# Start-up reordering: input chunks, first weight slab, forget weights and the opening matmuls

A Trainium2 kernel in raw Bass, reviewed for correctness before it was run.

## The reference

~~~python
import jax, jax.numpy as jnp
from jax import lax
import numpy as np
D_MODEL = 2048
BATCH = 1
SEQ = 256
DEPTH = 1
DEC_BATCH = 1
DEC_SEQ = 64
PAST_LEN = 128
CHUNK = 64
N_PAST_CHUNKS = 8
A_REACH = N_PAST_CHUNKS * CHUNK
HEAD_DIM = 128
H_A = 8
H_B = 8
W_A = H_A * HEAD_DIM
W_B = H_B * HEAD_DIM
REL_CLIP = 128
N_REL = 2 * REL_CLIP + 1
D_FF = 4 * D_MODEL
D_PLE = 256
Q_BLOCK = 128
RMS_EPS = 1e-6
D_IN = 3 * W_A + 3 * W_B + H_B + 2 * D_MODEL
SPLITS = [int(s) for s in np.cumsum([W_A, W_A, W_A, W_B, W_B, W_B, H_B, D_MODEL])]
SCALE = HEAD_DIM ** -0.5
NEG = -1e30
kernel_name = 'hybrid_chunkband_fox_stream_step'
def rmsnorm(x, g):
    x32 = x.astype(jnp.float32)
    y = x32 * lax.rsqrt(jnp.mean(x32 * x32, axis=-1, keepdims=True) + RMS_EPS)
    return (y * g.astype(jnp.float32)).astype(x.dtype)
def heads(t, h):
    return t.reshape(t.shape[:-1] + (h, HEAD_DIM))
def mix_inputs(h, g_mix, w_in, b_f):
    n = rmsnorm(h, g_mix)
    u = n @ w_in
    qa, ka, va, qb, kb, vb, fl, ga, gb = jnp.split(u, SPLITS, axis=-1)
    logf = jax.nn.log_sigmoid(fl.astype(jnp.float32) + b_f.astype(jnp.float32))
    return (heads(qa, H_A), heads(ka, H_A), heads(va, H_A),
            heads(qb, H_B), heads(kb, H_B), heads(vb, H_B), logf, ga, gb)
def rel_bias_lookup(table, dist):
    idx = np.clip(dist, -REL_CLIP, REL_CLIP) + REL_CLIP
    return jnp.take(table.astype(jnp.float32), jnp.asarray(idx), axis=1)
def band_attn_prompt(q, k, v, table):
    b, s, h, d = q.shape
    nc = s // CHUNK
    n_off = N_PAST_CHUNKS + 1
    qc = q.reshape(b, nc, CHUNK, h, d)
    pad = jnp.zeros((b, A_REACH, h, d), k.dtype)
    kp = jnp.concatenate([pad, k], axis=1).reshape(b, nc + N_PAST_CHUNKS, CHUNK, h, d)
    vp = jnp.concatenate([pad.astype(v.dtype), v], axis=1).reshape(b, nc + N_PAST_CHUNKS, CHUNK, h, d)
    scores = jnp.concatenate(
        [jnp.einsum('bcihd,bcjhd->bhcij', qc, kp[:, j:j + nc]) for j in range(n_off)],
        axis=-1).astype(jnp.float32) * SCALE
    kk = np.arange(n_off * CHUNK)
    k_chunk = kk // CHUNK - N_PAST_CHUNKS
    k_pos = k_chunk * CHUNK + kk % CHUNK
    q_pos = np.arange(CHUNK)
    bias = rel_bias_lookup(table, q_pos[:, None] - k_pos[None, :])
    valid = (np.arange(nc)[:, None] + k_chunk[None, :]) >= 0
    scores = jnp.where(valid[None, None, :, None, :], scores + bias[:, None], NEG)
    probs = jax.nn.softmax(scores, axis=-1).astype(v.dtype)
    out = sum(jnp.einsum('bhcij,bcjhd->bcihd', probs[..., j * CHUNK:(j + 1) * CHUNK], vp[:, j:j + nc])
              for j in range(n_off))
    return out.reshape(b, s, h, d)
def band_attn_sample(q, k_new, v_new, k_cache, v_cache, table):
    t = q.shape[1]
    L = k_cache.shape[1]
    k = jnp.concatenate([k_cache.astype(k_new.dtype), k_new], axis=1)
    v = jnp.concatenate([v_cache.astype(v_new.dtype), v_new], axis=1)
    scores = jnp.einsum('bqhd,bkhd->bhqk', q, k).astype(jnp.float32) * SCALE
    k_pos = np.concatenate([np.arange(L) - L, np.arange(t)])
    bias = rel_bias_lookup(table, np.arange(t)[:, None] - k_pos[None, :])
    probs = jax.nn.softmax(scores + bias[None], axis=-1).astype(v.dtype)
    out = jnp.einsum('bhqk,bkhd->bqhd', probs, v)
    return out, k[:, -L:], v[:, -L:]
def fox_prompt(q, k, v, logf):
    b, s, h, d = q.shape
    nb = s // Q_BLOCK
    Fk = jnp.cumsum(logf, axis=1).transpose(0, 2, 1)
    qb = q.reshape(b, nb, Q_BLOCK, h, d).transpose(1, 0, 2, 3, 4)
    Fq = Fk.reshape(b, h, nb, Q_BLOCK).transpose(2, 0, 1, 3)
    qpos = jnp.arange(s).reshape(nb, Q_BLOCK)
    kpos = jnp.arange(s)
    def block(args):
        qi, fqi, pi = args
        sc = (jnp.einsum('bqhd,bkhd->bhqk', qi, k).astype(jnp.float32) * SCALE
              + (fqi[..., None] - Fk[:, :, None, :]))
        sc = jnp.where(pi[:, None] >= kpos[None, :], sc, NEG)
        p = jax.nn.softmax(sc, axis=-1).astype(v.dtype)
        return jnp.einsum('bhqk,bkhd->bqhd', p, v)
    out = lax.map(block, (qb, Fq, qpos))
    return out.transpose(1, 0, 2, 3, 4).reshape(b, s, h, d)
def fox_sample(q, k_new, v_new, lf_new, k_cache, v_cache, lf_cache):
    t = q.shape[1]
    L = k_cache.shape[1]
    k = jnp.concatenate([k_cache.astype(k_new.dtype), k_new], axis=1)
    v = jnp.concatenate([v_cache.astype(v_new.dtype), v_new], axis=1)
    lf = jnp.concatenate([lf_cache.astype(jnp.float32), lf_new], axis=1)
    F = jnp.cumsum(lf, axis=1).transpose(0, 2, 1)
    sc = (jnp.einsum('bqhd,bkhd->bhqk', q, k).astype(jnp.float32) * SCALE
          + (F[:, :, L:, None] - F[:, :, None, :]))
    mask = (L + np.arange(t))[:, None] >= np.arange(L + t)[None, :]
    sc = jnp.where(mask[None, None], sc, NEG)
    p = jax.nn.softmax(sc, axis=-1).astype(v.dtype)
    return jnp.einsum('bhqk,bkhd->bqhd', p, v)
def finish_layer(h, oa, ob, ga, gb, ple, w_a_proj, w_b_proj, w_o, g_mlp, w_up, w_down,
                 g_ple, w_ple_gate, w_ple_proj):
    ya = oa.reshape(oa.shape[:2] + (W_A,)) @ w_a_proj
    yb = ob.reshape(ob.shape[:2] + (W_B,)) @ w_b_proj
    m = jax.nn.sigmoid(ga) * ya + jax.nn.sigmoid(gb) * yb
    h = h + m @ w_o
    a = rmsnorm(h, g_mlp) @ w_up
    h = h + jnp.square(jax.nn.relu(a)) @ w_down
    gate = jax.nn.sigmoid(rmsnorm(h, g_ple) @ w_ple_gate)
    return h + (ple.astype(h.dtype) @ w_ple_proj) * gate
def setup_inputs(seed: int = 0) -> dict:
    key = jax.random.key(seed)
    ks = jax.random.split(key, 32)
    f32 = jnp.float32
    la = min(A_REACH, PAST_LEN)
    def nrm(k, shape, scale=1.0):
        return jax.random.normal(k, shape, f32) * scale
    def gain(k, shape):
        return 1.0 + 0.05 * jax.random.normal(k, shape, f32)
    return {
        'x_prompt': nrm(ks[0], (BATCH, SEQ, D_MODEL)),
        'x_sample': nrm(ks[1], (DEC_BATCH, DEC_SEQ, D_MODEL)),
        'p_prompt': nrm(ks[2], (DEPTH, BATCH, SEQ, D_PLE)),
        'p_sample': nrm(ks[3], (DEPTH, DEC_BATCH, DEC_SEQ, D_PLE)),
        'cache_a_k': nrm(ks[4], (DEPTH, DEC_BATCH, la, H_A, HEAD_DIM)),
        'cache_a_v': nrm(ks[5], (DEPTH, DEC_BATCH, la, H_A, HEAD_DIM)),
        'cache_b_k': nrm(ks[6], (DEPTH, DEC_BATCH, PAST_LEN, H_B, HEAD_DIM)),
        'cache_b_v': nrm(ks[7], (DEPTH, DEC_BATCH, PAST_LEN, H_B, HEAD_DIM)),
        'cache_b_logf': jax.nn.log_sigmoid(3.0 + nrm(ks[8], (DEPTH, DEC_BATCH, PAST_LEN, H_B))),
        'g_mix': gain(ks[9], (DEPTH, D_MODEL)),
        'w_in': nrm(ks[10], (DEPTH, D_MODEL, D_IN), D_MODEL ** -0.5),
        'b_f': 3.0 + 0.5 * jax.random.normal(ks[11], (DEPTH, H_B), f32),
        'rel_bias': nrm(ks[12], (DEPTH, H_A, N_REL), 0.1),
        'w_a_proj': nrm(ks[13], (DEPTH, W_A, D_MODEL), W_A ** -0.5),
        'w_b_proj': nrm(ks[14], (DEPTH, W_B, D_MODEL), W_B ** -0.5),
        'w_o': nrm(ks[15], (DEPTH, D_MODEL, D_MODEL), D_MODEL ** -0.5),
        'g_mlp': gain(ks[16], (DEPTH, D_MODEL)),
        'w_up': nrm(ks[17], (DEPTH, D_MODEL, D_FF), D_MODEL ** -0.5),
        'w_down': nrm(ks[18], (DEPTH, D_FF, D_MODEL), D_FF ** -0.5),
        'g_ple': gain(ks[19], (DEPTH, D_MODEL)),
        'w_ple_gate': nrm(ks[20], (DEPTH, D_MODEL, D_MODEL), D_MODEL ** -0.5),
        'w_ple_proj': nrm(ks[21], (DEPTH, D_PLE, D_MODEL), D_PLE ** -0.5),
        'g_final': gain(ks[22], (D_MODEL,)),
    }
def reference(x_prompt, x_sample, p_prompt, p_sample, cache_a_k, cache_a_v, cache_b_k,
              cache_b_v, cache_b_logf, g_mix, w_in, b_f, rel_bias, w_a_proj, w_b_proj, w_o,
              g_mlp, w_up, w_down, g_ple, w_ple_gate, w_ple_proj, g_final):
    sa_kp, sa_vp, sb_kp, sb_vp, sb_lp = [], [], [], [], []
    sa_ks, sa_vs, sb_ks, sb_vs, sb_ls = [], [], [], [], []
    hp, hs = x_prompt, x_sample
    for i in range(DEPTH):
        qa, ka, va, qb, kb, vb, lf, ga, gb = mix_inputs(hp, g_mix[i], w_in[i], b_f[i])
        oa = band_attn_prompt(qa, ka, va, rel_bias[i])
        ob = fox_prompt(qb, kb, vb, lf)
        la = min(A_REACH, hp.shape[1])
        sa_kp.append(ka[:, -la:])
        sa_vp.append(va[:, -la:])
        sb_kp.append(kb)
        sb_vp.append(vb)
        sb_lp.append(lf)
        hp = finish_layer(hp, oa, ob, ga, gb, p_prompt[i], w_a_proj[i], w_b_proj[i], w_o[i],
                          g_mlp[i], w_up[i], w_down[i], g_ple[i], w_ple_gate[i], w_ple_proj[i])
        qa, ka, va, qb, kb, vb, lf, ga, gb = mix_inputs(hs, g_mix[i], w_in[i], b_f[i])
        oa, nka, nva = band_attn_sample(qa, ka, va, cache_a_k[i], cache_a_v[i], rel_bias[i])
        ob = fox_sample(qb, kb, vb, lf, cache_b_k[i], cache_b_v[i], cache_b_logf[i])
        sa_ks.append(nka)
        sa_vs.append(nva)
        sb_ks.append(kb)
        sb_vs.append(vb)
        sb_ls.append(lf)
        hs = finish_layer(hs, oa, ob, ga, gb, p_sample[i], w_a_proj[i], w_b_proj[i], w_o[i],
                          g_mlp[i], w_up[i], w_down[i], g_ple[i], w_ple_gate[i], w_ple_proj[i])
    y_prompt = rmsnorm(hp, g_final)
    y_sample = rmsnorm(hs, g_final)
    return (y_prompt, y_sample,
            jnp.stack(sa_kp), jnp.stack(sa_vp), jnp.stack(sb_kp), jnp.stack(sb_vp), jnp.stack(sb_lp),
            jnp.stack(sa_ks), jnp.stack(sa_vs), jnp.stack(sb_ks), jnp.stack(sb_vs), jnp.stack(sb_ls))
_drawn_inputs = setup_inputs
def setup_inputs(seed=0):
    import zlib
    import numpy as np
    out = dict(_drawn_inputs(seed))
    spreads = {}
    factors = {'cache_b_logf': 20.643, 'rel_bias': 7.67, 'g_ple': 22.38}
    for name, (base, spread) in spreads.items():
        noise = np.random.default_rng([zlib.crc32(name.encode()), seed]).standard_normal(out[name].shape)
        drawn = base * np.exp(spread * noise) if base else spread * noise
        out[name] = __import__('jax').numpy.asarray(drawn.astype(out[name].dtype))
    for name, factor in factors.items():
        out[name] = (out[name] * factor).astype(out[name].dtype)
    return out
~~~

## The kernel before

This version passed the check below.

Parts that the change does not touch are left out, as marked.

~~~python
import numpy as np
import concourse.bass as bass
from concourse import mybir
F32 = mybir.dt.float32
F32R = mybir.dt.float32r
ALU = mybir.AluOpType
ACT = mybir.ActivationFunctionType
AX_X = mybir.AxisListType.X
P = 128
D_MODEL = 2048
HEADS = 8
HD = 128
PAST = 128
NEW = 64
SEQ = 256
TOK = NEW + SEQ
KEYS = PAST + TOK
KB = D_MODEL // P
D_FF = 4 * D_MODEL
QUARTERS = D_FF // D_MODEL
D_PLE = 256
CHUNK = 64
SLAB_KB = 8
SLAB = SLAB_KB * P
SLOTS = 4
EPS = 1e-6
SCALE = HD ** -0.5
NEG = -1e30
REL_CLIP = 128
BIAS_ROW = 384
S0, S1 = 0, PAST + NEW
P0, P1, P2 = S1, S1 + P, S1 + P + SEQ
UNITS = 2 * HEADS
T_UNIT = 0
T_MERGE = T_UNIT + 3 * UNITS
T_OUT = T_MERGE + 3 * KB
T_FF = T_OUT + KB
T_PLE = T_FF + QUARTERS * 2 * KB
T_GATE = T_PLE + 2
T_END = T_GATE + KB
MIX, MLP, PLE, FINAL = range(4)
HEAD = 3
HEAD_SLABS = [2 * t for t in range(HEAD)] + [2 * t + 1 for t in range(HEAD)]
HEAD_BANKS = (2, 3, 0)
X_CHUNKS = ((0, 2), (2, 2), (4, 4), (8, 4), (12, 4))
WF_STEP = 24
WF_LOW = 32
WF_COLS = WF_STEP * (KB - 1) + P
LAST_TOK = TOK - 2 * P
Y_BLOCKS = 4
HALF_KB = KB // 2
Y_PIECES = ((0, 0), (0, 1), (1, 0), (1, 1), (2, 0), (2, 1), (0, 2), (0, 3), (1, 2), (1, 3))
Y_COLS = (0, D_MODEL, 2 * D_MODEL)
Y_BANKS = (0, 1, 6, 7, 4 + (T_GATE + KB - 1) % 2)
SUM_BANKS = (2, 3, 4 + T_GATE % 2)
class Panel:
    def __init__(self, first, stride=0, turn=0):
        self.first, self.stride, self.turn = first, stride, turn
        self.half = first % 2
    def plus(self, n):
# ... lines 61 to 72 left out
def hybrid_layer(nc, io):
    from contextlib import ExitStack
    with ExitStack() as ctx:
        def sb(name, shape, dt=F32):
            return ctx.enter_context(nc.sbuf_tensor(name, shape, dt))
        def sem(name):
            return ctx.enter_context(nc.semaphore(name))
        def under(name, shape, dt=F32):
            guard = nc.sbuf_tensor(name, shape, dt)
# ... lines 82 to 124 left out
        banks = ctx.enter_context(nc.psum_tensor("banks", [P, 8, 512], F32))
        SCORES, SAMPLE, VALUES, TURNED = 4, 5, 6, 7
        SUMS = VALUES
        GATE_BANK = 4
        FORGET = SAMPLE
        o_acc = banks[:, VALUES, 0:TOK]
        bias_rows = nc.dram_tensor("bias_rows", [HEADS, P, 2 * P], F32).ap()
        f_rows = nc.dram_tensor("f_rows", [HEADS, KEYS], F32).ap()
# ... lines 133 to 140 left out
        def f32(ap):
            return ap.bitcast(F32)
        def wf_part(low):
            first = WF_LOW * low
            pieces = wf[:, first:first + WF_STEP * (KB - 1) + HEADS]
# ... lines 146 to 227 left out
        def y_piece(n, at_bank):
            rows, group = Y_PIECES[n]
            first = Y_COLS[rows] + group * Y_BLOCKS * P
            if at_bank:
                return banks[:, Y_BANKS[n % len(Y_BANKS)], 0:Y_BLOCKS * P]
            return y_rows[:, first:first + Y_BLOCKS * P]
        def by_engine(n, e):
            return (n + 1 - e) // 2
        def after(eng, s, value):
            if not isinstance(value, int) or value > 0:
                eng.wait_ge(s, value)
        def stand(eng, s, value):
            eng.wait_ge(s, value)
            eng.sem_inc(s_pass, 1)
        block = ctx.enter_context(nc.Block())
        @block.sync
        def _(sp):
            def load_x(c):
                first, blocks = X_CHUNKS[c]
                cols = slice(first * TOK, (first + blocks) * TOK)
                sp.dma_start(h[:, cols], io["x_t"][:, cols]).then_inc(s_x[c], 16)
            def load_slab(s, slot):
                sp.dma_start(w_raw[:, slot, :], s).then_inc(s_slab[slot], 16)
            w = io["w_slabs"]
            sp.dma_start(gains[:, :], io["gains"]).then_inc(s_small, 16)
            for c in range(3):
                load_x(c)
            load_slab(w[1], 1)
            load_slab(w[2], 2)
            for c in range(3, len(X_CHUNKS)):
                load_x(c)
            load_slab(w[3], 3)
            slabs = 2 * T_END
            first = SLOTS + (slabs - SLOTS) % SLOTS
            for s in range(SLOTS, first):
                sp.wait_ge(s_wlo, s - SLOTS + 1)
                load_slab(w[s], s % SLOTS)
            with sp.Fori(0, (slabs - first) // SLOTS) as i:
                for j in range(SLOTS):
                    s = first + j
                    split = sp.snap(i * SLOTS + (s - SLOTS + 1))
                    sp.wait_ge(s_wlo, split)
                    load_slab(w[bass.ds(i * SLOTS + s, 1)].rearrange("a p n -> (a p) n"), s % SLOTS)
            for pair in range(len(Y_PIECES) // 2):
                rows, group = Y_PIECES[2 * pair]
                cols = slice(group * Y_BLOCKS * P, (group + 2) * Y_BLOCKS * P)
                src = y_rows[:, Y_COLS[rows] + cols.start:Y_COLS[rows] + cols.stop]
                sp.wait_ge(s_scaled[0], pair + 1)
                sp.wait_ge(s_scaled[1], pair + 1)
                dst = io["y"][rows * P:rows * P + P, cols] if rows < 2 else io["y_last"]
                sp.dma_start(dst, src).then_inc(s_stored, 16)
            sp.wait_ge(s_stored, 16 * (len(Y_PIECES) // 2))
        @block.tensor
        def _(pe):
            def multiply(t, hi, lo, ready=None, value=None, bank_read=False, second=None, between=None, base=0):
# ... lines 283 to 285 left out
                for half in range(2):
                    if half and between:
                        between()
                    pe.wait_ge(s_wlo, t.count(2, half + 1))
                    slot = 2 * t.half + half
                    for kk in range(SLAB_KB):
# ... lines 292 to 331 left out
                nc.tensor.matmul(o_acc[:, NEW:NEW + P], first, probs_t[:, P:2 * P], start=True, stop=True)
                nc.tensor.matmul(o_acc[:, NEW + P:TOK], first, probs_t[:, 2 * P:3 * P], start=True, stop=False)
                nc.tensor.matmul(o_acc[:, NEW + P:TOK], second, probs_t[:, 3 * P:4 * P], start=False, stop=True).then_inc(s_pv, 1)
            def mix_in(t, between=None, bank_read=False):
                multiply(t, x_hi, x_lo, between=between, bank_read=bank_read)
            def unit(t, earlier, before):
                mix_in(t)
                if earlier:
                    attend(earlier)
                scores(before)
                mix_in(t.plus(1))
                mix_in(t.plus(2), between=lambda: turn(before))
            def merge(t, first=False):
                multiply(t, o_hi, o_lo, s_olo if first else None, UNITS, second=2 + t.half)
            def head_step(t, k, slot):
                out = banks[:, HEAD_BANKS[t], 0:TOK]
                ws, xs = slice(k % SLAB_KB * P, (k % SLAB_KB + 1) * P), slice(k * TOK, (k + 1) * TOK)
                nc.tensor.matmul(out, w_hi[:, slot, ws], x_hi[:, xs], start=k == 0, stop=False)
                nc.tensor.matmul(out, w_hi[:, slot, ws], x_lo[:, xs], start=False, stop=False)
                return nc.tensor.matmul(out, w_lo[:, slot, ws], x_hi[:, xs], start=False, stop=k == KB - 1)
            def forget_step(k):
                out, ws, xs = banks[:, FORGET, 0:TOK], slice(k * WF_STEP, k * WF_STEP + P), slice(k * TOK, (k + 1) * TOK)
                nc.tensor.matmul(out, wf[:, ws], x_hi[:, xs], start=k == 0, stop=False)
                nc.tensor.matmul(out, wf[:, ws], x_lo[:, xs], start=False, stop=k == KB - 1)
            pe.wait_ge(s_idle, 1)
            for cols in (512,) * 13 + (256,) * 4:
                nc.tensor.matmul(banks[:, TURNED, 0:cols], blk(m_lo, 8, 2)[:, 0:P], blk(m_lo, 8, 2)[:, 0:cols], start=True, stop=True)
            pe.wait_ge(s_wf_lo, 1)
            for half in range(2):
                for t in range(HEAD):
                    s = half * HEAD + t
                    for k in range(half * SLAB_KB, (half + 1) * SLAB_KB):
                        if t == 0:
                            pe.wait_ge(s_xlo, k + 1)
                            forget_step(k)
                        if s == 0 and k == 0:
                            pe.wait_ge(s_first_lo, 1)
                        elif k % SLAB_KB == (SLAB_KB // 2 if s == 0 else 0):
                            pe.wait_ge(s_wlo, s + 1)
                        mm = head_step(t, k, s % SLOTS)
                    mm.then_inc(s_mul, 1)
                    if s == HEAD + 1:
                        pe.wait_ge(s_const, 3)
                        token_sums(0, 1)
            unit(Panel(T_UNIT + 3), None, Unit(0, 0))
            unit(Panel(T_UNIT + 6), Unit(0, 0), Unit(0, 1))
            unit(Panel(T_UNIT + 9), Unit(0, 1), Unit(1, 0))
            with pe.Fori(2, HEADS) as i:
                t = Panel(T_UNIT, 6, i)
                unit(t, Unit(i - 1, 0), Unit(i - 1, 1))
                unit(t.plus(3), Unit(i - 1, 1), Unit(i, 0))
            last = Unit(HEADS - 1, 1)
            def last_scores():
                attend(Unit(HEADS - 1, 0))
                scores(last)
            mix_in(Panel(T_MERGE), between=last_scores)
# ... lines 388 to 423 left out
            for s in range(4):
                pe.wait_ge(s_wlo, 2 * T_PLE + s + 1)
                if s == 1:
                    pe.wait_ge(s_acc, T_PLE)
# ... lines 428 to 488 left out
        def _(act):
            def split_weights(t, halves=(0, 1)):
                for half in halves:
                    slot = 2 * t.half + half
                    act.wait_ge(s_slab[slot], t.loads())
                    after(act, s_mul, t.count(2, half - SLOTS + 1))
                    nc.scalar.activation(w_hi[:, slot, :], w_raw[:, slot, :], ACT.Copy).then_inc(s_whi, 1)
            def split_slab(s):
                act.wait_ge(s_slab[s % SLOTS], 16 * (s // SLOTS + 1))
                after(act, s_mul, s - SLOTS + 1)
                nc.scalar.activation(w_hi[:, s % SLOTS, :], w_raw[:, s % SLOTS, :], ACT.Copy).then_inc(s_whi, 1)
            def root(n):
                act.wait_ge(s_sum, n)
# ... lines 502 to 504 left out
            def load_unit(u):
# ... lines 506 to 516 left out
                else:
# ... lines 518 to 522 left out
                    act.dma_start(f_query[0:NEW, 0:1], bass.AP(tensor=f_rows.tensor, offset=i * KEYS + PAST,
                                                               ap=[[1, NEW], [1, 1]]),
                                  allow_slow_non_contiguous=True).then_inc(s_ld[1], 16)
                act.dma_start(k_t[m][:, 0:PAST], head(io["k_cache_t"][m])).then_inc(s_ld[m], 16)
                act.dma_start(v_cache[m][:, :], head(io["v_cache"][m])).then_inc(s_ld[m], 16)
            def store_kv(u):
                m, i = u.mixer, u.head
                act.wait_ge(s_acc, u.count(3, T_UNIT + 3))
                for j, src in ((0, k_t[m][:, PAST:KEYS]), (1, v_t[m][:, NEW:NEW + TOK])):
                    out = io["kv_t"][2 * m + j][bass.ds(i, 1)].rearrange("a p n -> (a p) n")
                    act.dma_start(out, src).then_inc(s_kv[m], 16)
            def exps(u):
                after(act, s_inv, u.count())
                for n, (rows, c, a, b) in enumerate(((P, 1, P0, P1), (P, 2, P1, P2), (NEW, 0, S0, S1))):
                    act.wait_ge(s_max, u.count(3, n + 1))
                    nc.scalar.activation(probs[0:rows, a:b], probs[0:rows, a:b], ACT.Exp, bias=neg_max[0:rows, c:c + 1],
                                         accum_out=exp_sum[0:rows, c:c + 1]).then_inc(s_exp, 1)
            def copy_turned(u):
                act.wait_ge(s_turn, u.count(1, 1))
                after(act, s_pv, u.count())
                nc.scalar.activation(probs_t[:, P:4 * P], banks[:, TURNED, 0:3 * P], ACT.Copy).then_inc(s_tcopy, 1)
            def split_output(u):
                stand(act, s_pv, u.count(1, 1))
                nc.scalar.activation(blk(o_hi, u.head + HEADS * u.mixer), o_acc, ACT.Copy).then_inc(s_ohi, 1)
            act.dma_start(wf_raw[:, :], io["w_forget"]).then_inc(s_wf, 16)
            quarter_cols = SLAB // 2
            act.dma_start(w_raw[:, 0, 0:quarter_cols], io["w_slabs"][0][:, 0:quarter_cols]).then_inc(s_first, 16)
            act.dma_start(w_raw[:, 0, quarter_cols:SLAB], io["w_slabs"][0][:, quarter_cols:SLAB]).then_inc(s_slab[0], 16)
            act.dma_start(b_f[:, :], io["b_f"]).then_inc(s_forget, 16)
            act.dma_start(logf[:, 0:PAST], io["logf_cache_t"]).then_inc(s_forget, 16)
            act.wait_ge(s_const, 3)
            ready_root()
            act.wait_ge(s_wf, 16)
            act.wait_ge(s_zero, 2)
            nc.scalar.activation(wf_part(0), wf_blocks, ACT.Copy).then_inc(s_wf_hi, 1)
            act.wait_ge(s_small, 16)
            for c, (first, blocks) in enumerate(X_CHUNKS):
                act.wait_ge(s_x[c], 16)
                for n in range(first, first + blocks):
                    nc.scalar.activation(blk(x_hi, n), blk(h, n), ACT.Copy, scale=gain(MIX, n)).then_inc(s_xhi, 1)
                if c == 0:
                    act.wait_ge(s_first, 16)
                    nc.scalar.activation(w_hi[:, 0, 0:quarter_cols], w_raw[:, 0, 0:quarter_cols], ACT.Copy).then_inc(s_first_hi, 1)
                elif c == 1:
                    act.wait_ge(s_slab[0], 16)
                    nc.scalar.activation(w_hi[:, 0, quarter_cols:SLAB], w_raw[:, 0, quarter_cols:SLAB], ACT.Copy).then_inc(s_whi, 1)
                elif c == 2:
                    split_slab(1)
                    split_slab(2)
            split_slab(3)
            def square(c):
                nc.scalar.activation(squares(c), blk(h, 4 * c, 4), ACT.Square).then_inc(s_sqa, 1)
            square(0)
            square(1)
            split_slab(4)
            square(2)
            square(3)
            split_slab(5)
            rel = io["rel_rows"]
            act.dma_start(bias_rows, bass.AP(tensor=rel.tensor, offset=P - 1, ap=[[BIAS_ROW, HEADS], [-1, P], [1, 2 * P]])).then_inc(s_brow, 16)
            act.dma_start(io["rolled"][0], io["cache_a_k"][PAST - CHUNK:PAST, :]).then_inc(s_out, 16)
            act.dma_start(io["rolled"][1], io["cache_a_v"][PAST - CHUNK:PAST, :]).then_inc(s_out, 16)
            split_weights(Panel(3))
            root(1)
            act.wait_ge(s_xlo, KB)
            act.wait_ge(s_ssq, 1)
            act.wait_ge(s_mul, HEAD + 1)
            nc.scalar.activation(tm(5)[0:HEADS], banks[WF_LOW:WF_LOW + HEADS, FORGET, 0:TOK], ACT.Copy).then_inc(s_flow, 1)
            act.wait_ge(s_brow, 16)
            load_unit(Unit(0, 0))
# ... lines 593 to 603 left out
            act.dma_start(f_rows, f_sum[0:HEADS, :]).then_inc(s_fst, 16)
            act.dma_start(io["logf_t"], logf[:, PAST:KEYS]).then_inc(s_out, 16)
            split_weights(Panel(7), (0,))
            copy_turned(Unit(0, 0))
# ... lines 608 to 622 left out
            with act.Fori(2, HEADS) as i:
                t = Panel(T_UNIT, 6, i)
                unit(t, Unit(i - 1, 0), Unit(i - 1, 1), Unit(i, 0))
                unit(t.plus(3), Unit(i - 1, 1), Unit(i, 0), Unit(i, 1))
            def sigmoid(t, src, dst):
                act.wait_ge(s_acc, acc_count(t))
                nc.scalar.activation(tm(dst), tm(src), ACT.Sigmoid).then_inc(s_gate, 1)
            def merged(n):
                stand(act, s_merged, n + 1)
                nc.scalar.activation(blk(m_hi, n), tm(4), ACT.Copy).then_inc(s_mhi, 1)
            def merge(t, n):
                split_weights(t.plus(2))
# ... lines 635 to 657 left out
            act.wait_ge(s_kv[1], 32 * HEADS)
            act.dma_start(h[:, :], io["x_t"]).then_inc(s_h, 16)
            with act.Fori(1, KB // 2) as i:
                t = Panel(T_MERGE, 6, i)
                merge(t, i * 2)
                merge(t.plus(3), i * 2 + 1)
            def residual(t, n, which):
                stand(act, s_acc, acc_count(t))
                nc.scalar.activation(blk(x_hi, n), blk(h, n), ACT.Copy, scale=gain(which, n)).then_inc(s_xhi, 1)
            with act.Fori(0, KB // 2) as i:
                for j in range(2):
# ... lines 669 to 671 left out
            def hidden(t, number, n):
                split_weights(t.plus(2))
                stand(act, s_sqr, number + 1)
                nc.scalar.activation(blk(o_hi, n), tm(1), ACT.Copy).then_inc(s_ohi, 1)
            act.wait_ge(s_mul, 2 * T_FF)
            act.wait_ge(s_xlo, 2 * KB)
            act.dma_start(tm(4, 2), io["p_t"]).then_inc(s_p, 16)
            ready_root()
            split_weights(Panel(T_FF + 2))
            root(2)
            act.wait_ge(s_sqr, 1)
            nc.scalar.activation(blk(o_hi, 0), tm(1), ACT.Copy).then_inc(s_ohi, 1)
            act.wait_ge(s_p, 16)
            nc.scalar.activation(m_hi[:, 0:2 * TOK], tm(4, 2), ACT.Copy).then_inc(s_mhi, 1)
            hidden(Panel(T_FF + 1), 1, 1)
            with act.Fori(1, KB // 2) as i:
# ... lines 688 to 708 left out
            for s in range(4):
                act.wait_ge(s_mul, 2 * T_PLE + s + 1)
                g = 4 * (1 - s % 2)
                nc.scalar.activation(ple_part[:, s * 4 * TOK:(s + 1) * 4 * TOK].rearrange("p (n t) -> p n t", n=4),
                                     banks[:, g:g + 4, 0:TOK], ACT.Copy).then_inc(s_pread, 1)
                split_weights(Panel(T_PLE + 2 + s // 2), (s % 2,))
            root(3)
            def gate(t, n, ahead):
# ... lines 717 to 719 left out
                stand(act, s_sq, n + (2 * KB + 1))
                nc.scalar.activation(blk(h, n), blk(h, n), ACT.Copy, scale=gain(FINAL, n)).then_inc(s_hg, 1)
            with act.Fori(0, KB // 2 - 1) as i:
                for j in range(2):
# ... lines 724 to 730 left out
            sums = banks[:, SUM_BANKS[0]:SUM_BANKS[-1] + 1, 0:1].rearrange("p b n -> p (b n)")
            nc.scalar.activation(mean[:, 0:len(SUM_BANKS)], sums, ACT.Sqrt, bias=eps[:, :], scale=1.0 / D_MODEL).then_inc(s_row_root, 1)
            for n in range(0, len(Y_PIECES), 2):
                rows = Y_PIECES[n][0]
                act.wait_ge(s_row_rstd, 1 + rows // 2)
                act.wait_ge(s_turned_y, n + 1)
                nc.scalar.activation(y_piece(n, False), y_piece(n, True), ACT.Copy, scale=rstd[:, rows:rows + 1]).then_inc(s_scaled[0], 1)
            act.wait_ge(s_out, 16 * 3)
        @block.vector
        def _(dve):
            def split_weights(t, halves=(0, 1)):
                for half in halves:
                    slot = 2 * t.half + half
                    dve.wait_ge(s_whi, t.count(2, half + 1))
                    nc.vector.tensor_tensor(w_lo[:, slot, :], w_raw[:, slot, :], f32(w_hi[:, slot, :]), ALU.subtract).then_inc(s_wlo, 1)
            def summed(t, base=0):
                dve.wait_ge(s_mul, t.count(2, 2))
# ... lines 748 to 752 left out
            def split_input(n, which, number):
                dve.wait_ge(s_xhi, number + 1)
                nc.vector.scalar_tensor_tensor(out=blk(x_lo, n), in0=blk(h, n), scalar=gain(which, n), in1=f32(blk(x_hi, n)),
                                               op0=ALU.mult, op1=ALU.subtract).then_inc(s_xlo, 1)
            def evacuate(t, u, what, acc=None):
                acc = summed(t) if acc is None else acc
# ... lines 759 to 783 left out
            def split_output(u):
                dve.wait_ge(s_ohi, u.count(1, 1))
                n = u.head + HEADS * u.mixer
                nc.vector.tensor_tensor(blk(o_lo, n), o_acc, f32(blk(o_hi, n)), ALU.subtract).then_inc(s_olo, 1)
            def by_block(t, first, count, stride, at):
                return t[:, first:first + count * stride].rearrange("p (n c) -> p n c", n=count)[:, :, at:at + 32]
            def turn_values(u, rows=range(4)):
# ... lines 791 to 799 left out
            def turn_sample(u):
                dve.wait_ge(s_prob, u.count(3, 3))
                after(dve, s_pv, u.count())
                for i in range(NEW // 32):
                    for j in range(4):
                        src = by_block(probs[32 * i:32 * i + 32, 32 * j:32 * j + P], 0, 2, NEW, 0)
                        tr = nc.vector.transpose(by_block(probs_t[32 * j:32 * j + 32], 0, 2, NEW, 32 * i), src)
                tr.then_inc(s_sturned, 1)
            def split_slab(s):
                dve.wait_ge(s_whi, s + 1)
                nc.vector.tensor_tensor(w_lo[:, s % SLOTS, :], w_raw[:, s % SLOTS, :], f32(w_hi[:, s % SLOTS, :]), ALU.subtract).then_inc(s_wlo, 1)
            nc.vector.memset(f32(blk(m_lo, 8, 2)[:, 0:512]), 0.0).then_inc(s_idle, 1)
            nc.vector.memset(exp_sum[:, :], 1.0).then_inc(s_zero, 1)
            nc.vector.memset(eps[:, :], EPS).then_inc(s_eps, 1)
            nc.vector.memset(f32(wf[:, :]), 0.0).then_inc(s_zero, 1)
            dve.wait_ge(s_small, 16)
            dve.wait_ge(s_wf_hi, 1)
            nc.vector.tensor_tensor(wf_part(1), wf_blocks, f32(wf_part(0)), ALU.subtract).then_inc(s_wf_lo, 1)
            quarter_cols = SLAB // 2
            for c, (first, blocks) in enumerate(X_CHUNKS):
                for n in range(first, first + blocks):
                    split_input(n, MIX, n)
                if c == 0:
                    dve.wait_ge(s_first_hi, 1)
                    nc.vector.tensor_tensor(w_lo[:, 0, 0:quarter_cols], w_raw[:, 0, 0:quarter_cols], f32(w_hi[:, 0, 0:quarter_cols]),
                                            ALU.subtract).then_inc(s_first_lo, 1)
                elif c == 1:
                    dve.wait_ge(s_whi, 1)
                    nc.vector.tensor_tensor(w_lo[:, 0, quarter_cols:SLAB], w_raw[:, 0, quarter_cols:SLAB], f32(w_hi[:, 0, quarter_cols:SLAB]),
                                            ALU.subtract).then_inc(s_wlo, 1)
                elif c == 2:
                    split_slab(1)
                    split_slab(2)
            split_slab(3)
            dve.wait_ge(s_sqa, 2)
            nc.vector.tensor_tensor(squares(0), squares(0), squares(1), ALU.add).then_inc(s_sqd, 1)
            split_slab(4)
            dve.wait_ge(s_sqa, 4)
            nc.vector.tensor_tensor(squares(2), squares(2), squares(3), ALU.add).then_inc(s_sqd, 1)
            dve.wait_ge(s_sqd, 2)
            nc.vector.tensor_tensor(squares(0), squares(0), squares(2), ALU.add).then_inc(s_sqd, 1)
            split_slab(5)
            dve.wait_ge(s_sqd, 3)
            nc.vector.tensor_tensor(blk(ple_part, 0, 2), blk(ple_part, 0, 2), blk(ple_part, 2, 2), ALU.add).then_inc(s_sqd, 1)
            dve.wait_ge(s_sqd, 4)
            nc.vector.tensor_tensor(ssq[:, :], blk(ple_part, 0), blk(ple_part, 1), ALU.add).then_inc(s_ssq, 1)
            split_weights(Panel(3))
            inverse_rms(1)
            def head_sum(t):
                dve.wait_ge(s_mul, HEAD + t + 1)
                return banks[:, HEAD_BANKS[t], 0:TOK]
            lf = [tm(n)[0:HEADS] for n in range(6)]
# ... lines 852 to 854 left out
            nc.vector.tensor_tensor(lf[0], lf[4], rstd[0:HEADS, :], ALU.mult).then_inc(s_facc, 1)
            dve.wait_ge(s_xlo, KB)
            dve.wait_ge(s_ssq, 1)
            for m in range(2):
                nc.vector.memset(v_t[m][:, 0:NEW], 0.0).then_inc(s_zero, 1)
            evacuate(Panel(T_UNIT), Unit(0, 0), 0, head_sum(0))
            evacuate(Panel(T_UNIT + 1), Unit(0, 0), 1, head_sum(1))
# ... lines 862 to 866 left out
            dve.wait_ge(s_facc, 2)
            dve.wait_ge(s_forget, 32)
            step(nc.vector.tensor_scalar(lf[1], lf[0], b_f[:, 0:1], None, ALU.add), 1)
            step(nc.vector.scalar_tensor_tensor(out=lf[2], in0=lf[1], scalar=-1.0, in1=lf[1], op0=ALU.mult, op1=ALU.max), 2)
# ... lines 871 to 893 left out
            evacuate(Panel(T_UNIT + 5), Unit(0, 1), 2)
            dve.wait_ge(s_zero, 4)
            turn_values(Unit(0, 0))
            turn_sample(Unit(0, 0))
# ... lines 898 to 920 left out
            def merge(t, n):
# ... lines 922 to 928 left out
                dve.wait_ge(s_mhi, n + 1)
                nc.vector.tensor_tensor(blk(m_lo, n), tm(4), f32(blk(m_hi, n)), ALU.subtract).then_inc(s_mlo, 1)
            def merge_all(t, n):
                gate_logits(t, 0)
# ... lines 933 to 966 left out
            def hidden(t, number, n):
# ... lines 968 to 970 left out
                dve.wait_ge(s_ohi, number + (UNITS + 1))
                nc.vector.tensor_tensor(blk(o_lo, n), tm(1), f32(blk(o_hi, n)), ALU.subtract).then_inc(s_olo, 1)
            inverse_rms(2)
            hidden(Panel(T_FF), 0, 0)
            split_weights(Panel(T_FF + 2))
            dve.wait_ge(s_mhi, KB + 1)
            nc.vector.tensor_tensor(m_lo[:, 0:2 * TOK], tm(4, 2), f32(m_hi[:, 0:2 * TOK]), ALU.subtract).then_inc(s_mlo, 2)
            hidden(Panel(T_FF + 1), 1, 1)
            split_weights(Panel(T_FF + 3))
# ... lines 980 to 1036 left out
                nc.vector.tensor_tensor(token_half(blk(h, n), part), token_half(blk(h, n), part), token_half(tm(2), part), ALU.add).then_inc(s_plep, 1)
            dve.wait_ge(s_plep, KB + 1)
            dve.wait_ge(s_ssq, 3 * KB)
            nc.vector.tensor_tensor(token_half(sq, 1), token_half(blk(h, n), 1), token_half(blk(h, n), 1), ALU.mult).then_inc(s_gated[3], 1)
            dve.wait_ge(s_row_root, 1)
            nc.vector.reciprocal(rstd[:, 0:len(SUM_BANKS)], mean[:, 0:len(SUM_BANKS)]).then_inc(s_row_rstd, 1)
            for n in range(1, len(Y_PIECES), 2):
                rows = Y_PIECES[n][0]
                if n == 3:
                    nc.vector.reciprocal(rstd[0:LAST_TOK, 2:3], mean[LAST_TOK:P, 2:3]).then_inc(s_row_rstd, 1)
                dve.wait_ge(s_row_rstd, 1 + rows // 2)
                dve.wait_ge(s_turned_y, n + 1)
                nc.vector.tensor_scalar(y_piece(n, False), y_piece(n, True), rstd[:, rows:rows + 1], None, ALU.mult).then_inc(s_scaled[1], 1)
        @block.gpsimd
        def _(pool):
            nc.gpsimd.memset(ident[:, :], 0.0).then_inc(s_const, 1)
            nc.gpsimd.memset(ones[:, :], 1.0).then_inc(s_const, 1)
            pool.wait_ge(s_const, 1)
            nc.gpsimd.affine_select(out=ident[:, :], in_=ident[:, :], compare_op=ALU.not_equal, fill=1.0, base=0,
                                    pattern=[[-1, P]], channel_multiplier=1).then_inc(s_const, 1)
            def make_bias(u):
                m, i = u.mixer, u.head
                b = bias[m]
                stand(pool, s_ld[m], i * 80 + 80)
                if m == 0:
                    nc.gpsimd.memset(b[0:CHUNK, P1 - CHUNK:P1], NEG).then_inc(s_bias[0], 1)
                    nc.gpsimd.memset(b[0:CHUNK, P2 - CHUNK:P2], NEG).then_inc(s_bias[0], 1)
                    return
                parts = ((NEW, 0, S0, S1, 0, PAST), (P, 1, P0, P1, S1, 0), (P, 2, P1, P2, S1, P))
                for rows, c, a, e, key, base in parts:
                    nc.gpsimd.tensor_scalar(b[0:rows, a:e], f_keys[0:rows, key:key + e - a], -1.0, f_query[0:rows, c:c + 1],
                                            ALU.mult, ALU.add).then_inc(s_decay, 1)
                stand(pool, s_decay, i * 3 + 3)
                for rows, c, a, e, key, base in parts:
                    nc.gpsimd.affine_select(out=b[0:rows, a:e], in_=b[0:rows, a:e], compare_op=ALU.is_ge, fill=NEG, base=base,
# ... lines 1072 to 1085 left out
            def add_squares(done, ready, value, blocks=KB):
                pool.wait_ge(s_sum, done + 1)
                nc.gpsimd.memset(ssq[:, :], 0.0).then_inc(s_sqp, 1)
                pool.wait_ge(s_sqp, cleared[done])
                with pool.Fori(0, blocks) as n:
                    stand(pool, s_ssq, n + (done * KB + 1))
                    stand(pool, ready, n + value)
                    nc.gpsimd.tensor_tensor(sq[:, :], blk(h, n), blk(h, n), ALU.mult).then_inc(s_sq, 1)
                    pool.wait_ge(s_sq, n + (done * KB + 1))
                    nc.gpsimd.tensor_tensor(ssq[:, :], ssq[:, :], sq[:, :], ALU.add).then_inc(s_ssq, 1)
            cleared = {done: 1 + done for done in range(3)}
            add_squares(0, s_acc, T_OUT + 1)
            with pool.Fori(0, QUARTERS) as quarter:
                with pool.Fori(0, KB) as n:
                    pool.wait_ge(s_acc, quarter * (2 * KB) + n + (T_FF + 1))
                    nc.gpsimd.tensor_tensor(tm(1), tm(0), tm(0), ALU.mult).then_inc(s_sqr, 1)
            add_squares(1, s_acc, T_PLE - KB + 1)
            add_squares(2, s_hfin, 1, KB - 1)
            last = blk(h, KB - 1)
            pool.wait_ge(s_ssq, 3 * KB)
            pool.wait_ge(s_plep, KB)
            nc.gpsimd.tensor_tensor(token_half(sq, 0), token_half(last, 0), token_half(last, 0), ALU.mult).then_inc(s_squared, 1)
            pool.wait_ge(s_squared, 1)
            pool.wait_ge(s_gated[3], 1)
            nc.gpsimd.tensor_scalar(last, last, gain(FINAL, KB - 1), None, ALU.mult).then_inc(s_last_hg, 1)
def slabs_of(w):
# ... lines 1112 to 1114 left out
def kernel(**inputs):
# ... lines 1116 to 1124 left out
    w_forget = w_in[:, 6 * wa:6 * wa + HEADS].reshape(KB, P, HEADS).transpose(1, 0, 2).reshape(P, KB * HEADS)
    qkv = slabs_of(w_in[:, 0:6 * wa]).reshape(2, 3, HEADS, 2, P, SLAB)
    put(T_UNIT, qkv.transpose(2, 0, 1, 3, 4, 5).reshape(-1, 2, P, SLAB))
    gates = slabs_of(w_in[:, 6 * wa + HEADS:]).reshape(2, KB, 2, P, SLAB)
    merge = np.stack([slabs_of(a["w_a_proj"][0])[:, 0], slabs_of(a["w_b_proj"][0])[:, 0]], 1)
    put(T_MERGE, np.stack([gates[0], gates[1], merge], 1).reshape(-1, 2, P, SLAB))
    put(T_OUT, slabs_of(a["w_o"][0]))
    up, down = a["w_up"][0], a["w_down"][0]
    for q in range(QUARTERS):
        part = slice(q * D_MODEL, (q + 1) * D_MODEL)
        put(T_FF + 2 * KB * q, slabs_of(up[:, part]))
        put(T_FF + 2 * KB * q + KB, slabs_of(down[part]))
    proj = a["w_ple_proj"][0].reshape(2, P, 4, 4, P).transpose(2, 1, 3, 0, 4).reshape(4, P, SLAB)
    put(T_PLE, proj.reshape(2, 2, P, SLAB))
    put(T_GATE, slabs_of(a["w_ple_gate"][0]))
    slabs[0:2 * HEAD] = slabs[HEAD_SLABS]
    def by_block(sample, prompt):
        t = np.concatenate([sample.reshape(NEW, -1), prompt.reshape(SEQ, -1)], 0)
        return np.ascontiguousarray(t.T.reshape(-1, P, TOK).transpose(1, 0, 2).reshape(P, -1))
    gains = np.stack([a["g_mix"][0], a["g_mlp"][0], a["g_ple"][0], a["g_final"]], 0)
    table = a["rel_bias"][0][:, ::-1]
    rel = np.concatenate([np.repeat(table[:, 0:1], REL_CLIP - 1, 1), table], 1)[:, 0:BIAS_ROW]
    arrays = {
        "w_slabs": slabs,
        "w_forget": np.ascontiguousarray(w_forget),
        "x_t": by_block(a["x_sample"], a["x_prompt"]),
        "p_t": by_block(a["p_sample"], a["p_prompt"]),
        "gains": np.ascontiguousarray(gains.reshape(4, KB, P).transpose(2, 0, 1).reshape(P, 4 * KB)),
        "b_f": np.ascontiguousarray(a["b_f"].reshape(HEADS, 1)),
        "rel_rows": np.ascontiguousarray(rel),
        "logf_cache_t": np.ascontiguousarray(a["cache_b_logf"][0, 0].T),
        "k_cache_t": np.ascontiguousarray(np.stack([a["cache_a_k"][0, 0], a["cache_b_k"][0, 0]]).transpose(0, 2, 3, 1)),
        "v_cache": np.ascontiguousarray(np.stack([a["cache_a_v"][0, 0], a["cache_b_v"][0, 0]]).transpose(0, 2, 1, 3)),
        "cache_a_k": np.ascontiguousarray(a["cache_a_k"].reshape(PAST, wa)),
        "cache_a_v": np.ascontiguousarray(a["cache_a_v"].reshape(PAST, wa)),
    }
    outputs = {
        "y": (2 * P, D_MODEL),
        "y_last": (P, D_MODEL // 2),
        "kv_t": (4, HEADS, P, TOK),
        "logf_t": (HEADS, TOK),
# ... lines 1166 to 1168 left out
    io = {n: nc.dram_tensor("in_" + n, v.shape, F32, kind="ExternalInput").ap() for n, v in arrays.items()}
    io |= {n: nc.dram_tensor("out_" + n, s, F32, kind="ExternalOutput").ap() for n, s in outputs.items()}
# ... lines 1171 to 1187 left out
~~~

## The change

The change shortens the time before the first useful matmul. The first two input blocks become their own contiguous loads, and the small loads move to other queues so that the first half slab of weights goes out first. The tensor engine then starts each of the first eight contraction steps as soon as its own high and low parts are ready. The forget-gate matmuls trail the main ones by two blocks, so their weights can be split later, and the warm-up is cut to match.

~~~diff
--- before.py
+++ after.py
@@ -41,9 +41,11 @@
 MIX, MLP, PLE, FINAL = range(4)
 HEAD = 3
 HEAD_SLABS = [2 * t for t in range(HEAD)] + [2 * t + 1 for t in range(HEAD)]
 HEAD_BANKS = (2, 3, 0)
-X_CHUNKS = ((0, 2), (2, 2), (4, 4), (8, 4), (12, 4))
+X_CHUNKS = ((0, 1), (1, 1), (2, 2), (4, 4), (8, 4), (12, 4))
+X_ALONE = 2
+FORGET_LAG = 2
 WF_STEP = 24
 WF_LOW = 32
 WF_COLS = WF_STEP * (KB - 1) + P
 LAST_TOK = TOK - 2 * P
@@ -244,20 +246,22 @@
         def _(sp):
             def load_x(c):
                 first, blocks = X_CHUNKS[c]
                 cols = slice(first * TOK, (first + blocks) * TOK)
-                sp.dma_start(h[:, cols], io["x_t"][:, cols]).then_inc(s_x[c], 16)
+                src = io["x_first"][c] if c < X_ALONE else io["x_t"][:, cols]
+                sp.dma_start(h[:, cols], src).then_inc(s_x[c], 16)
             def load_slab(s, slot):
                 sp.dma_start(w_raw[:, slot, :], s).then_inc(s_slab[slot], 16)
             w = io["w_slabs"]
-            sp.dma_start(gains[:, :], io["gains"]).then_inc(s_small, 16)
-            for c in range(3):
+            for c in range(4):
                 load_x(c)
             load_slab(w[1], 1)
             load_slab(w[2], 2)
-            for c in range(3, len(X_CHUNKS)):
+            for c in range(4, len(X_CHUNKS)):
                 load_x(c)
             load_slab(w[3], 3)
+            sp.dma_start(b_f[:, :], io["b_f"]).then_inc(s_forget, 16)
+            sp.dma_start(logf[:, 0:PAST], io["logf_cache_t"]).then_inc(s_forget, 16)
             slabs = 2 * T_END
             first = SLOTS + (slabs - SLOTS) % SLOTS
             for s in range(SLOTS, first):
                 sp.wait_ge(s_wlo, s - SLOTS + 1)
@@ -343,33 +347,44 @@
                 mix_in(t.plus(2), between=lambda: turn(before))
             def merge(t, first=False):
                 multiply(t, o_hi, o_lo, s_olo if first else None, UNITS, second=2 + t.half)
             def head_step(t, k, slot):
+                first = t == 0 and k < SLAB_KB
+                if first:
+                    pe.wait_ge(s_xhi, k + 1)
+                    pe.wait_ge(s_first_hi if k < SLAB_KB // 2 else s_whi, 1)
                 out = banks[:, HEAD_BANKS[t], 0:TOK]
                 ws, xs = slice(k % SLAB_KB * P, (k % SLAB_KB + 1) * P), slice(k * TOK, (k + 1) * TOK)
                 nc.tensor.matmul(out, w_hi[:, slot, ws], x_hi[:, xs], start=k == 0, stop=False)
+                if first:
+                    pe.wait_ge(s_xlo, k + 1)
                 nc.tensor.matmul(out, w_hi[:, slot, ws], x_lo[:, xs], start=False, stop=False)
+                if first:
+                    pe.wait_ge(s_first_lo if k < SLAB_KB // 2 else s_wlo, 1)
                 return nc.tensor.matmul(out, w_lo[:, slot, ws], x_hi[:, xs], start=False, stop=k == KB - 1)
             def forget_step(k):
                 out, ws, xs = banks[:, FORGET, 0:TOK], slice(k * WF_STEP, k * WF_STEP + P), slice(k * TOK, (k + 1) * TOK)
                 nc.tensor.matmul(out, wf[:, ws], x_hi[:, xs], start=k == 0, stop=False)
                 nc.tensor.matmul(out, wf[:, ws], x_lo[:, xs], start=False, stop=k == KB - 1)
             pe.wait_ge(s_idle, 1)
-            for cols in (512,) * 13 + (256,) * 4:
+            for cols in (512,) * 8 + (256,) * 2:
                 nc.tensor.matmul(banks[:, TURNED, 0:cols], blk(m_lo, 8, 2)[:, 0:P], blk(m_lo, 8, 2)[:, 0:cols], start=True, stop=True)
-            pe.wait_ge(s_wf_lo, 1)
             for half in range(2):
                 for t in range(HEAD):
                     s = half * HEAD + t
                     for k in range(half * SLAB_KB, (half + 1) * SLAB_KB):
-                        if t == 0:
+                        if s == HEAD:
                             pe.wait_ge(s_xlo, k + 1)
-                            forget_step(k)
-                        if s == 0 and k == 0:
-                            pe.wait_ge(s_first_lo, 1)
-                        elif k % SLAB_KB == (SLAB_KB // 2 if s == 0 else 0):
+                        if k % SLAB_KB == 0 and s:
                             pe.wait_ge(s_wlo, s + 1)
                         mm = head_step(t, k, s % SLOTS)
+                        if t == 0 and k >= FORGET_LAG:
+                            if k == FORGET_LAG:
+                                pe.wait_ge(s_wf_lo, 1)
+                            forget_step(k - FORGET_LAG)
+                    if s == HEAD:
+                        for k in range(KB - FORGET_LAG, KB):
+                            forget_step(k)
                     mm.then_inc(s_mul, 1)
                     if s == HEAD + 1:
                         pe.wait_ge(s_const, 3)
                         token_sums(0, 1)
@@ -543,19 +558,13 @@
                 nc.scalar.activation(probs_t[:, P:4 * P], banks[:, TURNED, 0:3 * P], ACT.Copy).then_inc(s_tcopy, 1)
             def split_output(u):
                 stand(act, s_pv, u.count(1, 1))
                 nc.scalar.activation(blk(o_hi, u.head + HEADS * u.mixer), o_acc, ACT.Copy).then_inc(s_ohi, 1)
-            act.dma_start(wf_raw[:, :], io["w_forget"]).then_inc(s_wf, 16)
             quarter_cols = SLAB // 2
             act.dma_start(w_raw[:, 0, 0:quarter_cols], io["w_slabs"][0][:, 0:quarter_cols]).then_inc(s_first, 16)
-            act.dma_start(w_raw[:, 0, quarter_cols:SLAB], io["w_slabs"][0][:, quarter_cols:SLAB]).then_inc(s_slab[0], 16)
-            act.dma_start(b_f[:, :], io["b_f"]).then_inc(s_forget, 16)
-            act.dma_start(logf[:, 0:PAST], io["logf_cache_t"]).then_inc(s_forget, 16)
+            act.dma_start(wf_raw[:, :], io["w_forget"]).then_inc(s_wf, 16)
             act.wait_ge(s_const, 3)
             ready_root()
-            act.wait_ge(s_wf, 16)
-            act.wait_ge(s_zero, 2)
-            nc.scalar.activation(wf_part(0), wf_blocks, ACT.Copy).then_inc(s_wf_hi, 1)
             act.wait_ge(s_small, 16)
             for c, (first, blocks) in enumerate(X_CHUNKS):
                 act.wait_ge(s_x[c], 16)
                 for n in range(first, first + blocks):
@@ -563,11 +572,15 @@
                 if c == 0:
                     act.wait_ge(s_first, 16)
                     nc.scalar.activation(w_hi[:, 0, 0:quarter_cols], w_raw[:, 0, 0:quarter_cols], ACT.Copy).then_inc(s_first_hi, 1)
                 elif c == 1:
+                    act.wait_ge(s_wf, 16)
+                    act.wait_ge(s_zero, 2)
+                    nc.scalar.activation(wf_part(0), wf_blocks, ACT.Copy).then_inc(s_wf_hi, 1)
+                elif c == 2:
                     act.wait_ge(s_slab[0], 16)
                     nc.scalar.activation(w_hi[:, 0, quarter_cols:SLAB], w_raw[:, 0, quarter_cols:SLAB], ACT.Copy).then_inc(s_whi, 1)
-                elif c == 2:
+                elif c == 3:
                     split_slab(1)
                     split_slab(2)
             split_slab(3)
             def square(c):
@@ -812,10 +825,8 @@
             nc.vector.memset(exp_sum[:, :], 1.0).then_inc(s_zero, 1)
             nc.vector.memset(eps[:, :], EPS).then_inc(s_eps, 1)
             nc.vector.memset(f32(wf[:, :]), 0.0).then_inc(s_zero, 1)
             dve.wait_ge(s_small, 16)
-            dve.wait_ge(s_wf_hi, 1)
-            nc.vector.tensor_tensor(wf_part(1), wf_blocks, f32(wf_part(0)), ALU.subtract).then_inc(s_wf_lo, 1)
             quarter_cols = SLAB // 2
             for c, (first, blocks) in enumerate(X_CHUNKS):
                 for n in range(first, first + blocks):
                     split_input(n, MIX, n)
@@ -823,12 +834,15 @@
                     dve.wait_ge(s_first_hi, 1)
                     nc.vector.tensor_tensor(w_lo[:, 0, 0:quarter_cols], w_raw[:, 0, 0:quarter_cols], f32(w_hi[:, 0, 0:quarter_cols]),
                                             ALU.subtract).then_inc(s_first_lo, 1)
                 elif c == 1:
+                    dve.wait_ge(s_wf_hi, 1)
+                    nc.vector.tensor_tensor(wf_part(1), wf_blocks, f32(wf_part(0)), ALU.subtract).then_inc(s_wf_lo, 1)
+                elif c == 2:
                     dve.wait_ge(s_whi, 1)
                     nc.vector.tensor_tensor(w_lo[:, 0, quarter_cols:SLAB], w_raw[:, 0, quarter_cols:SLAB], f32(w_hi[:, 0, quarter_cols:SLAB]),
                                             ALU.subtract).then_inc(s_wlo, 1)
-                elif c == 2:
+                elif c == 3:
                     split_slab(1)
                     split_slab(2)
             split_slab(3)
             dve.wait_ge(s_sqa, 2)
@@ -1048,8 +1062,9 @@
                 dve.wait_ge(s_turned_y, n + 1)
                 nc.vector.tensor_scalar(y_piece(n, False), y_piece(n, True), rstd[:, rows:rows + 1], None, ALU.mult).then_inc(s_scaled[1], 1)
         @block.gpsimd
         def _(pool):
+            pool.dma_start(gains[:, :], io["gains"]).then_inc(s_small, 16)
             nc.gpsimd.memset(ident[:, :], 0.0).then_inc(s_const, 1)
             nc.gpsimd.memset(ones[:, :], 1.0).then_inc(s_const, 1)
             pool.wait_ge(s_const, 1)
             nc.gpsimd.affine_select(out=ident[:, :], in_=ident[:, :], compare_op=ALU.not_equal, fill=1.0, base=0,
@@ -1140,15 +1155,17 @@
     slabs[0:2 * HEAD] = slabs[HEAD_SLABS]
     def by_block(sample, prompt):
         t = np.concatenate([sample.reshape(NEW, -1), prompt.reshape(SEQ, -1)], 0)
         return np.ascontiguousarray(t.T.reshape(-1, P, TOK).transpose(1, 0, 2).reshape(P, -1))
+    x_t = by_block(a["x_sample"], a["x_prompt"])
     gains = np.stack([a["g_mix"][0], a["g_mlp"][0], a["g_ple"][0], a["g_final"]], 0)
     table = a["rel_bias"][0][:, ::-1]
     rel = np.concatenate([np.repeat(table[:, 0:1], REL_CLIP - 1, 1), table], 1)[:, 0:BIAS_ROW]
     arrays = {
         "w_slabs": slabs,
         "w_forget": np.ascontiguousarray(w_forget),
-        "x_t": by_block(a["x_sample"], a["x_prompt"]),
+        "x_first": np.ascontiguousarray(x_t[:, 0:X_ALONE * TOK].reshape(P, X_ALONE, TOK).transpose(1, 0, 2)),
+        "x_t": x_t,
         "p_t": by_block(a["p_sample"], a["p_prompt"]),
         "gains": np.ascontiguousarray(gains.reshape(4, KB, P).transpose(2, 0, 1).reshape(P, 4 * KB)),
         "b_f": np.ascontiguousarray(a["b_f"].reshape(HEADS, 1)),
         "rel_rows": np.ascontiguousarray(rel),
~~~

## The check

The check is the build for the chip, then a run in the instruction-level simulator with its race detector on. The run must end, and the outputs must be finite and agree with the reference within bounds. The ways it can end:

A. it passes
B. a data race: two accesses to the same memory (SBUF, PSUM or DRAM) that nothing orders, a PSUM bank conflict among them
C. a semaphore race: a wait that different increments can meet, or an increment or clear that is not ordered with a wait and can change what the wait sees
D. deadlock or hang: instructions wait on each other for ever, whether the build finds the cycle, the simulator stops, or the run times out
E. NaN or inf turns up in an output or on the way
F. wrong values: finite, but they differ from the reference by more than the check allows
G. a read of memory that was never written or still holds another tile's data, or an access out of bounds
H. the build refuses the kernel: no space, an operand or instruction that the hardware rules do not allow, or a check of the builder such as low-precision accumulation
I. the chip stops the program with an error

## The review, before the run

**Least trusted place: the load of slab 0's second half.** The old ACT prologue held two loads of slab 0. One was `w_raw[:, 0, 0:quarter_cols]` on `s_first`, and the other was `w_raw[:, 0, quarter_cols:SLAB]` with `.then_inc(s_slab[0], 16)`. The diff deletes the second.

The other loads removed from ACT reappear elsewhere. `wf_raw` stays on ACT, and `b_f` and `logf` go to SP. `gains`, formerly on SP, is now on Pool. SP's prologue loads x chunks, `w[1]`, `w[2]`, `w[3]`, `b_f` and `logf`. Nothing there loads slot 0, and Pool issues only `gains`. The hunk line offsets add up, so no net gain or loss of lines is hidden in omitted lines.

**Who can raise `s_slab[0]`?** The only remaining source is SP's steady loop.
- `T_END` is 258, so `slabs` is 516, `(516 - 4) % 4` is 0 and `first` is 4.
- The first `Fori` trip therefore handles slab 4 into slot 0, behind `sp.wait_ge(s_wlo, split)` with value 1.
- The first `s_wlo` increment comes from DVE in its `elif c == 2` branch, behind `dve.wait_ge(s_whi, 1)`.
- The first `s_whi` increment comes from ACT in its `elif c == 2` branch, behind `act.wait_ge(s_slab[0], 16)`.

The cycle is SP on `s_wlo`, DVE on `s_whi`, ACT on `s_slab[0]`, and back to SP. ACT and DVE run in program order, so `split_slab(1)`, which could also raise `s_whi`, is never reached.

PE stops too. ACT has produced x blocks 0 to 3, so `s_xhi` is 4. At k = 4, `pe.wait_ge(s_xhi, k + 1)` needs 5, and the following wait on `s_whi` could not be met either. Pool stands at `s_ld[0]`, which ACT never raises. The run cannot end.

The unwritten half of `w_raw` is never read, because the wait that guards it never passes. An uninitialised read therefore does not come first.

**Checked and found safe before the stop:**
- x chunks: six chunks cover blocks 0 to 15 once. `io["x_first"][c]` is [P, TOK] and matches `h[:, cols]`. The `s_x` list is not shown, but other code uses `len(X_CHUNKS)`.
- `gains` on Pool: ACT and DVE both still wait `s_small` at 16 before reading it.
- `s_forget`: two DMAs still make 32, and DVE waits for all 32.
- `wf`: the zero fill is ordered before ACT's copy by `s_zero` at 2. DVE's subtract waits `s_wf_hi`, and PE waits `s_wf_lo` before `forget_step(0)`.
- PE k = 0 to 3: `x_hi` is covered by `s_xhi`, `x_lo` by `s_xlo`, and the first weight quarter by `s_first_hi` and `s_first_lo`.
- Lagged forget steps: k − 2 runs over 0 to 5 in the first half and 6 to 13 in the second. Steps 14 and 15 follow, so all 16 run once with correct start and stop flags.
- PSUM: the forget group is in bank 5 and the head groups are in banks 2, 3 and 0. No `start` clears another open group.
- `mm.then_inc(s_mul, 1)` after the last two forget steps is still attached to the head matmul. ACT's read of the forget bank waits `s_mul` at `HEAD + 1`, so that matmul's increment no longer covers forget steps 14 and 15. This would be a race on bank 5, but the run stops before it.

**Numerics:** the split and accumulation are the same in kind as before.

Chances: A 2, B 3, C 1, D 91, E 0, F 0, G 1, H 2, I 0.

Forecast: D

## The result

The version deadlocked.

~~~text
DeadlockException: Deadlock detected!
simulate(): machine quiescent with 29 timeline(s) still parked — deadlock:
  core 0 I-173: parked on SemWait { wait: SyncWait { sync_type: semaphore, id: 128, ant_name: Some("x_hi_ready"), wait_mode: sem_ge_imm, wait_value: Some(5), wait_reg: None }, receive_overhead_ns: 12 }
  core 0 I-3060: parked on SemWait { wait: SyncWait { sync_type: semaphore, id: 100, ant_name: Some("slab_loaded0"), wait_mode: sem_ge_imm, wait_value: Some(16), wait_reg: None }, receive_overhead_ns: 8 }
  core 0 I-3062: parked on DeviceAcquire { device: Engine { engine: Activation, component: WAIT_STAGE }, role: OTHER, parts: DeviceParts { mask: 65535, mode: 0 } }
  core 0 I-3063: parked on DeviceAcquire { device: Engine { engine: Activation, component: WAIT_STAGE }, role: OTHER, parts: DeviceParts { mask: 65535, mode: 0 } }
  core 0 I-3064: parked on DeviceAcquire { device: Engine { engine: Activation, component: WAIT_STAGE }, role: OTHER, parts: DeviceParts { mask: 65535, mode: 0 } }
  core 0 I-3065: parked on DeviceAcquire { device: Engine { engine: Activation, component: WAIT_STAGE }, role: OTHER, parts: DeviceParts { mask: 65535, mode: 0 } }
  core 0 I-3067: parked on DeviceAcquire { device: Engine { engine: Activation, component: WAIT_STAGE }, role: OTHER, parts: DeviceParts { mask: 65535, mode: 0 } }
  core 0 I-3069: parked on DeviceAcquire { device: Engine { engine: Activation, component: WAIT_STAGE }, role: OTHER, parts: DeviceParts { mask: 65535, mode: 0 } }
  core 0 I-3071: parked on DeviceAcquire { device: Engine { engine: Activation, component: WAIT_STAGE }, role: OTHER, parts: DeviceParts { mask: 65535, mode: 0 } }
  core 0 I-3072: parked on DeviceAcquire { device: Engine { engine: Activation, component: WAIT_STAGE }, role: OTHER, parts: DeviceParts { mask: 65535, mode: 0 } }
  core 0 I-3077: parked on DeviceAcquire { device: Engine { engine: Activation, component: ISSUE_QUEUE }, role: OTHER, parts: DeviceParts { mask: 65535, mode: 0 } }
  core 0 I-4242: parked on SemWait { wait: SyncWait { sync_type: semaphore, id: 104, ant_name: Some("slab_hi_ready"), wait_mode: sem_ge_imm, wait_value: Some(1), wait_reg: None }, receive_overhead_ns: 7 }
  core 0 I-4244: parked on DeviceAcquire { device: Engine { engine: DVE, component: WAIT_STAGE }, role: OTHER, parts: DeviceParts { mask: 65535, mode: 0 } }
  core 0 I-4246: parked on DeviceAcquire { device: Engine { engine: DVE, component: WAIT_STAGE }, role: OTHER, parts: DeviceParts { mask: 65535, mode
~~~

## The repair

A later version passed the same check. Against the failing version:

~~~diff
--- before.py
+++ after.py
@@ -246,19 +246,22 @@
         def _(sp):
             def load_x(c):
                 first, blocks = X_CHUNKS[c]
                 cols = slice(first * TOK, (first + blocks) * TOK)
                 src = io["x_first"][c] if c < X_ALONE else io["x_t"][:, cols]
                 sp.dma_start(h[:, cols], src).then_inc(s_x[c], 16)
             def load_slab(s, slot):
                 sp.dma_start(w_raw[:, slot, :], s).then_inc(s_slab[slot], 16)
             w = io["w_slabs"]
-            for c in range(4):
+            for c in range(3):
+                load_x(c)
+            sp.dma_start(w_raw[:, 0, SLAB // 2:SLAB], w[0][:, SLAB // 2:SLAB]).then_inc(s_slab[0], 16)
+            for c in range(3, 4):
                 load_x(c)
             load_slab(w[1], 1)
             load_slab(w[2], 2)
             for c in range(4, len(X_CHUNKS)):
                 load_x(c)
             load_slab(w[3], 3)
             sp.dma_start(b_f[:, :], io["b_f"]).then_inc(s_forget, 16)
             sp.dma_start(logf[:, 0:PAST], io["logf_cache_t"]).then_inc(s_forget, 16)
             slabs = 2 * T_END
~~~

## Why

**The fault.** In the version before, ACT loaded slab 0 in two pieces. The first used `s_first`. The second was `act.dma_start(w_raw[:, 0, quarter_cols:SLAB], io["w_slabs"][0][:, quarter_cols:SLAB]).then_inc(s_slab[0], 16)`.

The change deletes the second piece and puts it on no other queue. The other loads that moved all reappear: `gains` on Pool, `b_f` and `logf` on SP, and `wf_raw` later on ACT. The wait `act.wait_ge(s_slab[0], 16)` stays and only moves from `c == 1` to `c == 2`.

**Order of events.**
- ACT runs chunks (0, 1), (1, 1) and (2, 2). That is four `x_hi` blocks, so `s_xhi` is 4. Its next instruction of note is `act.wait_ge(s_slab[0], 16)`. The tool shows this as `slab_loaded0` with value 16.
- DVE finishes `x_lo` blocks 0 to 3 and stands at `dve.wait_ge(s_whi, 1)`. The first `s_whi` increment comes after ACT's wait in ACT's order. The tool shows this as `slab_hi_ready` with value 1.
- PE finishes k = 0 to 3 of the first head panel. At k = 4, `pe.wait_ge(s_xhi, k + 1)` needs 5. Block 4 belongs to chunk `(4, 4)`, which ACT reaches only after the same wait. The tool shows this as `x_hi_ready` with value 5.
- SP is the only engine left that can raise `s_slab[0]`. `T_END` is 258, so `slabs` is 516 and `first` is 4. The next load into slot 0 is slab 4 on the first trip of the `Fori`, behind a wait for `s_wlo` at 1. The first `s_wlo` increment comes after DVE's wait in DVE's order.

So ACT waits for SP, SP for DVE, and DVE for ACT. The lines parked on `WAIT_STAGE` and `ISSUE_QUEUE` are instructions held up on ACT and DVE behind these waits.

**The repair.** One line removes the fault: `sp.dma_start(w_raw[:, 0, SLAB // 2:SLAB], w[0][:, SLAB // 2:SLAB]).then_inc(s_slab[0], 16)`. It stands before SP's first wait, so no semaphore wait holds it back.

It is a cure and not a silencer. It writes the missing half of slot 0 and gives the 16 that ACT waits for. The count for slab 4 also comes right, since `16 * (s // SLOTS + 1)` is 32 and the two loads into slot 0 that signal `s_slab[0]` give 32. Dropping the wait instead would have let ACT read a half slab that nothing had written (not run).

Splitting `range(4)` into `range(3)` and `range(3, 4)` only places the new load ahead of x chunk 3. By the code, any place ahead of SP's first wait on `s_wlo` would also end the cycle (not run).

**Not settled.** The tool text is cut off, so the waits of SP and Pool are read from the code and not from the message. The repair leaves the lagged forget steps, the shorter warm-up and the moved small loads as they were. The later version passed with them, so none of them is needed to explain the failure.

## On a chip

Yes: the awaited increment does not exist in the program ahead of the cycle, so a chip would hang too and the run would end in a timeout. This rests on the code and on the Trainium skill's page "Debugging Trainium Hangs", which lists unsatisfiable semaphore waits as a cause of kernel hangs; no chip run is shown.

## The review in hindsight

The forecast was right. The deciding step was to follow each load that the diff removes to its new place: "The diff deletes the second", then "Nothing there loads slot 0". The review then asked "Who can raise `s_slab[0]`?" and closed the cycle with real numbers. The wait for 5 on `s_xhi` that it named is the one the tool prints; the 4 reached so far comes from the code.

There is one real flaw. On the forget bank the review says "This would be a race on bank 5". The later version passed the race detector without touching those lines.

The review looked only at the `s_mul` wait. In ACT's order `root(1)` comes before the read of the forget bank, and `root` waits on `s_sum`. PE issues `token_sums(0, 1)` at `s == HEAD + 1`, after all the forget steps. If that call is what raises `s_sum`, whose increment is in lines left out, the read was ordered.

The count was off as well. Forget steps 13, 14 and 15 follow the last head matmul, not just 14 and 15.

## What to carry to other kernels

When a change moves loads between queues, list every removed `dma_start` with its semaphore and find the line that replaces it. For each wait that remains, name the increment that can meet it first and check that this increment does not itself stand behind the wait. A slot that a loop refills can hide a missing first load, because the semaphore still has a producer in the code, only too late. Before calling a read unordered, go through all the earlier waits on the reading engine and not only the nearest one.
